# A change to a kernel

A Trainium2 kernel in Tile. Each change is traced through the code before it is run; then its result is given, and at the end why.

## The inputs

From the reference program:

~~~python
D_MODEL = 2048
BATCH = 1
SEQ = 256
DEPTH = 1
CHUNK = 64
HEAD_DIM = 128
D_MIX = D_MODEL
W_A = 6 * HEAD_DIM
W_B = 6 * HEAD_DIM
N_POOL_GROUPS = 4
POOL_WINDOWS = (2, 4, 8, 16)
G_C = HEAD_DIM
W_C = N_POOL_GROUPS * G_C
D_IN_TOT = 3 * W_A + 2 * W_B + W_C
K_SHORT = 3
K_CONFORMER = 31
K_FFN = 3
D_FF = 5632
RMS_EPS = 1e-6
LN_EPS = 1e-5
kernel_name = "hybrid_conv_pool_streaming_trunk"
_drawn_inputs = setup_inputs
def setup_inputs(seed: int = 0) -> dict:
    key = jax.random.key(seed)
    ks = jax.random.split(key, 20)
    f32 = jnp.float32
    nrm = lambda k, shape, scale: jax.random.normal(k, shape, f32) * scale
    gain = lambda k, shape: 1.0 + 0.05 * jax.random.normal(k, shape, f32)
    return {
        "x": jax.random.normal(ks[0], (BATCH, SEQ, D_MODEL), f32),
        "norm_mix_pre": gain(ks[1], (DEPTH, D_MODEL)),
        "norm_mix_post": gain(ks[2], (DEPTH, D_MODEL)),
        "norm_ffn_pre": gain(ks[3], (DEPTH, D_MODEL)),
        "norm_ffn_post": gain(ks[4], (DEPTH, D_MODEL)),
        "w_in": nrm(ks[5], (DEPTH, D_MODEL, D_IN_TOT), D_MODEL ** -0.5),
        "conv_a_w": nrm(ks[6], (DEPTH, K_SHORT, W_A), K_SHORT ** -0.5),
        "conv_b_w": nrm(ks[7], (DEPTH, K_CONFORMER, W_B), K_CONFORMER ** -0.5),
        "conv_b_bias": nrm(ks[8], (DEPTH, W_B), 0.01),
        "ln_b_gain": gain(ks[9], (DEPTH, W_B)),
        "ln_b_bias": nrm(ks[10], (DEPTH, W_B), 0.01),
        "pool_w": nrm(ks[11], (DEPTH, N_POOL_GROUPS, G_C, G_C), G_C ** -0.5),
        "pool_scale": 1.0 + 0.1 * jax.random.normal(ks[12], (DEPTH, W_C), f32),
        "w_out": nrm(ks[13], (DEPTH, D_MIX, D_MODEL), D_MIX ** -0.5),
        "w_up": nrm(ks[14], (DEPTH, D_MODEL, 2 * D_FF), D_MODEL ** -0.5),
        "conv_ffn_w": nrm(ks[15], (DEPTH, K_FFN, 2 * D_FF), K_FFN ** -0.5),
        "conv_ffn_bias": nrm(ks[16], (DEPTH, 2 * D_FF), 0.01),
        "w_down": nrm(ks[17], (DEPTH, D_FF, D_MODEL), D_FF ** -0.5),
    }
def setup_inputs(seed=0):
    import zlib
    import numpy as np
    out = dict(_drawn_inputs(seed))
    spreads = {}
    factors = {'conv_b_bias': 6.861, 'ln_b_gain': 2.693, 'ln_b_bias': 22.232, 'conv_ffn_bias': 6.916}
    for name, (base, spread) in spreads.items():
        noise = np.random.default_rng([zlib.crc32(name.encode()), seed]).standard_normal(out[name].shape)
        drawn = base * np.exp(spread * noise) if base else spread * noise
        out[name] = __import__('jax').numpy.asarray(drawn.astype(out[name].dtype))
    for name, factor in factors.items():
        out[name] = (out[name] * factor).astype(out[name].dtype)
    return out
~~~

## The kernel

This version passes the check below.

~~~python
from contextlib import ExitStack
import concourse.bass as bass
import concourse.tile as tile
from concourse import mybir
from concourse.masks import make_identity
from concourse._compat import with_exitstack
F32 = mybir.dt.float32
F32R = mybir.dt.float32r
BF16 = mybir.dt.bfloat16
AF = mybir.ActivationFunctionType
ALU = mybir.AluOpType
P = 128
T = 256
D = 2048
KD = D // P
N_HEADS = 6
N_POOL = 4
K_B = 31
KF = 44
RMS_EPS = 1e-6
LN_EPS = 1e-5
WINDOWS = (2, 4, 8, 16)
_FIELDS = [
    ("g_mix", KD), ("g_post", KD), ("g_ffn", KD), ("ca", 3 * N_HEADS), ("cb", K_B * N_HEADS),
    ("cbb", N_HEADS), ("lng", N_HEADS), ("lnb", N_HEADS), ("ps", N_POOL), ("cf", 3 * 2 * KF),
    ("cfb", 2 * KF),
]
_AT, _n = {}, 0
for _name, _w in _FIELDS:
    _AT[_name] = _n
    _n += _w
NV = _n
GROUP_IN, GROUP_UP = 4, 8
IN_PAIRS = (
    [("head", i, (18 + i, 24 + i)) for i in range(N_HEADS)]
    + [("pool", g, (30 + g, 31 + g)) for g in range(0, N_POOL, 2)]
    + [
        x
        for i in range(0, N_HEADS, 2)
        for x in (
            ("cv", i, (6 + i, 12 + i)),
            ("cv", i + 1, (7 + i, 13 + i)),
            ("b", i, (i, i + 1)),
        )
    ]
)
IN_ORDER = [m for _, _, pair in IN_PAIRS for m in pair]
OUT_ORDER = [12, 13, 14, 15] + list(range(0, 12))
FREE = 10
OUT_TILES = (
    [(k, m) for k in range(FREE) for m in range(8)]
    + [(k, m) for k in range(FREE) for m in range(8, 12)]
    + [(k, m) for g in (0, 4, 8) for k in range(FREE, KD) for m in range(g, g + 4)]
    + [(k, m) for m in range(12, KD) for k in range(KD)]
)
UP_ORDER = [x for j in range(KF) for x in (j, KF + j)]
NATURAL = list(range(KF))
PAD = 8
AHEAD = 4
SLOT, SPLIT, TAP = 11.2, 4.9, 1.65
LOAD = {"head": 2.8, "pool": 3.2, "cv": 3.2, "b": 2.8}
@with_exitstack
def trunk_kernel(ctx: ExitStack, tc, xt, xr, vec, g_row, pool_w, w_in, w_out, w_up, w_down, out):
    nc = tc.nc
    const = ctx.enter_context(tc.tile_pool(name="const", bufs=1))
    units = ctx.enter_context(tc.tile_pool(name="units", bufs=5))
    psum = ctx.enter_context(tc.tile_pool(name="psum", bufs=3, space=bass.MemoryType.PSUM))
    psmall = ctx.enter_context(tc.tile_pool(name="psmall", bufs=2, space=bass.MemoryType.PSUM))
    stat = ctx.enter_context(tc.tile_pool(name="stat", bufs=2))
    stream = (
        [w_in[i] for i in range(68)]
        + [w_out[i] for i in range(32)]
        + [w_up[i] for i in range(176)]
        + [w_down[i] for i in range(88)]
    )
    raws, parts = {}, {}
    pinned, loading = [True], [True]
    def pin(ins, where=pinned):
        if where[0]:
            tc.keep_in_program_order(ins)
        return ins
    class InOrder:
        def __init__(self, engine):
            self.engine = engine
        def __getattr__(self, name):
            issue = getattr(self.engine, name)
            return lambda *a, **kw: pin(issue(*a, **kw))
    tensor, vector, scalar, gpsimd = (
        InOrder(e) for e in (nc.tensor, nc.vector, nc.scalar, nc.gpsimd)
    )
    def cut(pieces):
        n = 1024 // pieces
        return [slice(c * n, (c + 1) * n) for c in range(pieces)]
    def load(i, pieces=1):
        raws[i] = units.tile([P, 1024], F32, tag="raw", bufs=4, name=f"raw{i}")
        for s in cut(pieces):
            pin(nc.sync.dma_start(raws[i][:, s], stream[i][:, s]), loading)
    def split_hi(i, pieces=1, ahead=None):
        if i not in raws:
            load(i)
        hi = units.tile([P, 1024 + PAD], F32R, tag="whi", name=f"whi{i}")[:, :1024]
        lo = units.tile([P, 1024 + PAD], F32R, tag="wlo", name=f"wlo{i}")[:, :1024]
        parts[i] = (hi, lo)
        for j, s in enumerate(cut(pieces)):
            if ahead:
                ahead(j)
            pin(nc.scalar.activation(hi[:, s], raws[i][:, s], AF.Copy))
    def split_lo(i, pieces=1, ahead=None):
        raw = raws.pop(i)
        hi, lo = parts[i]
        for j, s in enumerate(cut(pieces)):
            if ahead:
                ahead(j)
            pin(nc.vector.tensor_tensor(
                lo[:, s], raw[:, s], hi[:, s].bitcast(F32), ALU.subtract
            ))
    done = [0]
    def ahead(i, fn=None):
        todo = range(done[0], min(i + AHEAD + 1, len(stream)))
        done[0] = max(done[0], todo.stop)
        for j in todo:
            split_hi(j)
            if fn:
                fn()
                fn = None
            split_lo(j)
        if fn:
            fn()
    background, late, waiting = [], [], []
    clock, closed, credit = [0], [False], [0.0]
    def work(cost, fn):
        background.append((cost, fn))
    def later(n, fn, cost=0):
        late.append((clock[0] + n, fn, cost))
    def begin(u):
        clock[0] += 1
        credit[0] = min(credit[0], TAP) + SLOT - SPLIT
        due = [e for e in late if e[0] <= clock[0]]
        for e in due:
            late.remove(e)
            credit[0] -= e[2]
            e[1]()
        ahead(u)
        while waiting:
            evacuate = waiting.pop(0)
            credit[0] -= evacuate[0]
            evacuate[1]()
        while background and not closed[0] and credit[0] >= background[0][0]:
            cost, fn = background.pop(0)
            credit[0] -= cost
            fn()
    def finish_background():
        while background or late:
            while background and not closed[0]:
                background.pop(0)[1]()
            if late:
                late.pop(0)[1]()
    xT = const.tile([P, KD, T], F32, name="xT")
    vec_sb = const.tile([P, NV], F32, name="vec_sb")
    n_first = 3 * KD
    def load_x(k, n):
        src = xt[k // 4][:, (k % 4) * T : (k % 4 + n) * T]
        pin(nc.sync.dma_start(xT[:, k : k + n].rearrange("p k t -> p (k t)"), src), loading)
    load_x(0, 2)
    scalar.dma_start(vec_sb[:, :n_first], vec[:, :n_first])
    load(0, 2)
    for c in range(1, 4):
        load_x(2 * c, 2)
        load(c)
    idle = const.tile([P, P], BF16, name="idle")
    vector.memset(idle, 0.0)
    table = const.tile([P, 1], F32, name="table")
    scalar.activation(table, idle[:, :1], AF.Copy)
    def banks(name):
        return psum.tile([P, 2, 512], F32, tag="mm", name=name)
    def keep_busy(n):
        warm = banks("warm")[:, 0]
        for _ in range(n):
            tc.keep_in_program_order(
                tensor.matmul(
                    warm, idle, idle[:, None, :].to_broadcast([P, 4, P]), start=True, stop=True
                )
            )
    keep_busy(10)
    def v(name, i):
        return vec_sb[:, _AT[name] + i : _AT[name] + i + 1]
    ones = const.tile([P, P], F32, name="ones")
    gpsimd.memset(ones, 1.0)
    ident = const.tile([P, P], F32, name="ident")
    make_identity(nc, ident)
    mhalf = const.tile([P, 2], F32, name="mhalf")
    gpsimd.memset(mhalf, -0.5)
    def rsqrt(ssq, n, count, eps, name):
        m = stat.tile([P, n], F32, tag=f"m{n}", name=f"m_{name}")
        pin(nc.vector.tensor_scalar(m, ssq, 1.0 / count, eps, ALU.mult, ALU.add))
        r = stat.tile([P, n], F32, tag=f"r{n}", name=f"r_{name}")
        gpsimd.tensor_tensor(r, m, mhalf[:, :n], ALU.pow)
        return r
    def squares_by_token(parts_, name):
        ps = psmall.tile([P, 512], F32, tag="small", name=f"ss_{name}")
        cols = [(t, o) for t in parts_ for o in range(0, t.shape[-1], T)]
        for h in range(2):
            for n, (t, o) in enumerate(cols):
                tensor.matmul(
                    ps[:, h : h + 1], t[:, o + h * P : o + (h + 1) * P], ones[:, :1],
                    start=(n == 0), stop=(n == len(cols) - 1),
                )
        return ps[:, :2]
    def token_rsqrt(parts_, count, eps, name):
        return rsqrt(squares_by_token(parts_, name), 2, count, eps, name)
    def over_partitions(r, name):
        ps = psmall.tile([P, 512], F32, tag="small", name=f"bc_{name}")
        for h in range(2):
            tensor.matmul(
                ps[:, h * P : (h + 1) * P], r[:, h : h + 1].to_broadcast([P, P]), ident,
                start=True, stop=True,
            )
        return ps[:, :T]
    def product(ps, w_hi, w_lo, h, opens, last, part=None):
        terms = [(0, w_hi, h[:, 0]), (1, w_hi, h[:, 1]), (2, w_lo, h[:, 0])]
        if part is not None:
            terms = terms[part : part + 1]
        for n, w, x in terms:
            tensor.matmul(
                ps, w, x, start=opens and n == 0, stop=last and n == 2, skip_group_check=True
            )
    def wide_product(ps, w_hi, w_lo, h, opens, last):
        def by_lo():
            tensor.matmul(ps[:, :T], w_lo, h[:, 0], start=False, stop=False)
        if last:
            by_lo()
        tensor.matmul(ps, w_hi, h, start=opens, stop=last)
        if not last:
            by_lo()
    def mm_column(u0, ps, ht, order=NATURAL, wide=False):
        for h in range(2):
            begin(u0 + h)
            whi, wlo = parts.pop(u0 + h)
            for kk in range(8):
                k = 8 * h + kk
                c = slice(kk * P, (kk + 1) * P)
                args = (whi[:, c], wlo[:, c], ht[:, order[k]], k == 0, k == KD - 1)
                if wide:
                    wide_product(ps, *args)
                else:
                    product(ps[:, :T], *args)
    def mm_pair(u0, name, ht, order=NATURAL, wide=False):
        ps = banks(name)
        mm_column(u0, ps[:, 0], ht, order, wide)
        mm_column(u0 + 2, ps[:, 1], ht, order, wide)
        return ps if wide else ps[:, :, :T]
    def mm_group(u0, name, ht, n, before, order=NATURAL):
        pss = []
        for m in range(n // 4):
            ps = banks(f"{name}{m}")
            pss += [ps[:, j].rearrange("p (j t) -> p j t", j=2) for j in range(2)]
        rows = 8 // n
        for u in range(KD // rows):
            for kk in range(rows):
                before(rows * u + kk)
            begin(u0 + u)
            whi, wlo = parts.pop(u0 + u)
            for kk in range(rows):
                k = rows * u + kk
                for part in range(3):
                    for m in range(n):
                        c = slice((kk * n + m) * P, (kk * n + m + 1) * P)
                        product(
                            pss[m // 2][:, m % 2], whi[:, c], wlo[:, c], ht[:, order[k]],
                            k == 0 and m % 2 == 0, k == KD - 1, part,
                        )
        return pss
    def padded(pool, name, **kw):
        t = pool.tile([P, KD, 2 * T + PAD], F32R, name=name, **kw)
        return t[:, :, : 2 * T].rearrange("p k (j t) -> p k j t", j=2)
    def twice(t):
        return t[:, None, :].to_broadcast([P, 2, T])
    with tc.tile_pool(name="mix", bufs=1) as mix, tc.tile_pool(name="mixt", bufs=2) as mixt:
        h1 = padded(const, "h1", tag="ht")
        stats = {}
        yo = mix.tile([P, KD, T], F32, name="yo")
        x_rows = yo.rearrange("p k t -> p (k t)")
        sq_x = stat.tile([P, 2, 2], F32, tag="sq_x", bufs=1, name="sq_x")
        def load_rows(j):
            c = slice(j * 1024, (j + 1) * 1024)
            pin(nc.sync.dma_start(x_rows[:, c], xr[:, c]), loading)
        def square_rows(j):
            c = slice(j * 1024, (j + 1) * 1024)
            scalar.activation(
                x_rows[:, c], x_rows[:, c], AF.Square,
                accum_out=sq_x[:, j // 2, j % 2 : j % 2 + 1],
            )
        def make_hi(k, ht, gain):
            pin(nc.scalar.activation(ht[:, k, 0], xT[:, k], AF.Copy, scale=v(gain, k)))
        def make_lo(k, ht, gain):
            pin(nc.vector.scalar_tensor_tensor(
                ht[:, k, 1], xT[:, k], v(gain, k), ht[:, k, 0].bitcast(F32),
                ALU.mult, ALU.subtract,
            ))
        def step(n):
            ks = (2 * n, 2 * n + 1)
            if n > 3:
                load_x(2 * n, 2)
            if n:
                for k in ks:
                    make_hi(k, h1, "g_mix")
                split_hi(n, 2 if n < 3 else 1)
                for k in ks:
                    make_lo(k, h1, "g_mix")
                split_lo(n, 2 if n < 3 else 1)
            else:
                split_hi(0, 2, ahead=lambda j: make_hi(j, h1, "g_mix"))
                split_lo(0, 2, ahead=lambda j: make_lo(j, h1, "g_mix"))
            if n > 3:
                load_rows(n - 4)
            for j in {5: (0,), 6: (1,), 7: (2, 3)}.get(n, ()):
                square_rows(j)
            done[0] = n + 1
        def scales_a():
            total = stat.tile([P, 2], F32, tag="m2", name="ss_x")
            vector.tensor_reduce(total, sq_x, mybir.AxisListType.X, ALU.add)
            stats["rx"] = rsqrt(total, 2, D, RMS_EPS, "x")
        def start(k):
            if k % 2 == 0:
                for n in range(done[0], min(k // 2 + AHEAD + 1, KD // 2)):
                    step(n)
            if k == 8:
                later(2, scales_a)
                later(6, lambda: token_scales())
            if k == 12:
                pin(nc.sync.dma_start(vec_sb[:, n_first:], vec[:, n_first:]), loading)
        first = mm_group(0, "in", h1, GROUP_IN, start)
        edge = mix.tile([P, N_POOL, 16], F32, name="edge")
        for g, w in enumerate(WINDOWS):
            for t in range(w - 1):
                gpsimd.memset(edge[:, g, t : t + 1], float(w) / (t + 1))
        pw_sb = mix.tile([P, N_POOL, P], F32, name="pw_sb")
        pin(nc.sync.dma_start(pw_sb, pool_w.rearrange("g c d -> c g d")), loading)
        loading[0] = False
        y_t = padded(mix, "y_t")
        glu6 = mix.tile([P, N_HEADS, T], F32, name="glu6")
        acc6 = mix.tile([P, N_HEADS, 2, T], F32, name="acc6")
        totals = [mix.tile([P, T], F32, name=f"lnt{j}") for j in range(2)]
        def token_scales():
            bc = over_partitions(stats["rx"], "x")
            r_bc = mix.tile([P, T], F32, name="r_bc")
            scalar.activation(r_bc, bc, AF.Copy)
            rr_bc = mix.tile([P, T], F32, name="rr_bc")
            scalar.activation(rr_bc, bc, AF.Square)
            stats["r"], stats["rr"] = r_bc, rr_bc
        def keep_hi(k, y):
            scalar.activation(y_t[:, k, 0], y, AF.Copy)
        def keep_lo(k, y):
            vector.tensor_tensor(y_t[:, k, 1], y, y_t[:, k, 0].bitcast(F32), ALU.subtract)
        def keep(k, y):
            keep_hi(k, y)
            keep_lo(k, y)
        def tmp(name):
            return mixt.tile([P, T], F32, tag="t", bufs=7, name=name)
        heads = {}
        def head_glu(i, ps):
            vg = mixt.tile([P, 2, T], F32, tag="vg", name=f"vg{i}")
            vector.tensor_tensor(vg, ps, twice(stats["r"]), ALU.mult)
            scalar.activation(vg[:, 1], vg[:, 1], AF.Sigmoid)
            glu = glu6[:, i]
            gpsimd.tensor_tensor(glu, vg[:, 0], vg[:, 1], ALU.mult)
            acc = [acc6[:, i, j] for j in range(2)]
            cb = lambda s: v("cb", (K_B - 1 - s) * N_HEADS + i)
            def open_():
                scalar.activation(
                    acc[0], glu, AF.Identity, scale=cb(0), bias=v("cbb", i)
                )
                scalar.activation(acc[1], glu, AF.Copy, scale=cb(1))
            def tap(s):
                a, o = acc[s % 2], s - s % 2
                vector.scalar_tensor_tensor(
                    a[:, o:], glu[:, : T - o], cb(s), a[:, o:], ALU.mult, ALU.add
                )
            def close():
                gpsimd.tensor_tensor(
                    acc[0][:, 1:], acc[0][:, 1:], acc[1][:, : T - 1], ALU.add
                )
                if i:
                    a = heads[0][0] if i == 1 else totals[0]
                    gpsimd.tensor_tensor(totals[0], a, acc[0], ALU.add)
            heads[i] = acc
            def enqueue():
                work(0, open_)
                for s in range(2, K_B):
                    work(TAP, lambda s=s: tap(s))
                work(0, close)
            later(1, enqueue)
        def layer_norm():
            acc = [heads[i][0] for i in range(N_HEADS)]
            sq = [heads[i][1] for i in range(N_HEADS)]
            tot = totals
            def mean():
                closed[0] = True
                later(5, mean_product)
            def mean_product():
                ps = psmall.tile([P, 512], F32, tag="small", name="ln_mean")
                tensor.matmul(ps[:, :T], ones, tot[0], start=True, stop=True)
                mu = mix.tile([P, T], F32, name="mu")
                scalar.activation(mu, ps[:, :T], AF.Copy, scale=1.0 / (N_HEADS * P))
                stats["mu"] = mu
                closed[0] = False
            def centre(i):
                vector.tensor_tensor(acc[i], acc[i], stats["mu"], ALU.subtract)
                scalar.activation(sq[i], acc[i], AF.Square)
                if i:
                    a = sq[0] if i == 1 else tot[1]
                    gpsimd.tensor_tensor(tot[1], a, sq[i], ALU.add)
            def variance():
                closed[0] = True
                later(3, variance_product)
            def variance_product():
                stats["rl"] = token_rsqrt([tot[1]], N_HEADS * P, LN_EPS, "ln")
                later(1, spread)
            def spread():
                stats["ln"] = over_partitions(stats["rl"], "ln")
                closed[0] = False
            def finish(i):
                if i < N_HEADS:
                    vector.tensor_tensor(acc[i], acc[i], stats["ln"], ALU.mult)
                    scalar.activation(
                        acc[i], acc[i], AF.Silu, scale=v("lng", i), bias=v("lnb", i)
                    )
                    keep_hi(N_HEADS + i, acc[i])
                if i:
                    keep_lo(N_HEADS + i - 1, acc[i - 1])
            work(0, mean)
            for i in range(N_HEADS):
                work(TAP, lambda i=i: centre(i))
            work(0, variance)
            for i in range(N_HEADS + 1):
                work(2 * TAP, lambda i=i: finish(i))
        def pool_group(g, u):
            w = WINDOWS[g]
            pad = 16
            up = mixt.tile([P, pad + T], F32, tag="up", name=f"up{g}")
            gpsimd.memset(up[:, :pad], 0.0)
            vector.tensor_tensor(up[:, pad:], u, stats["r"], ALU.mult)
            s, step, at = up, 1, 0
            while step < w:
                n = mixt.tile([P, pad + T], F32, tag="t", bufs=7, name=f"win{g}_{step}")
                at += step
                gpsimd.tensor_tensor(
                    n[:, at:], s[:, at:], s[:, at - step : pad + T - step], ALU.add
                )
                s, step = n, 2 * step
            def close():
                vector.tensor_tensor(
                    s[:, pad : pad + w - 1], s[:, pad : pad + w - 1], edge[:, g, : w - 1],
                    ALU.mult,
                )
                pooled = tmp(f"pooled{g}")
                vector.scalar_tensor_tensor(
                    pooled, s[:, pad:], 1.0 / w, up[:, pad:], ALU.mult, ALU.subtract
                )
                later(4, lambda: product(pooled), 2)
            def product(pooled):
                ps = psmall.tile([P, 512], F32, tag="small", name=f"pool{g}")
                tensor.matmul(ps[:, :T], pw_sb[:, g], pooled, start=True, stop=True)
                k = 2 * N_HEADS + g
                scalar.activation(y_t[:, k, 0], ps[:, :T], AF.Copy, scale=v("ps", g))
                vector.scalar_tensor_tensor(
                    y_t[:, k, 1], ps[:, :T], v("ps", g), y_t[:, k, 0].bitcast(F32),
                    ALU.mult, ALU.subtract,
                )
            later(3, close, 3)
        def short_conv(i, ps):
            ca = lambda k: v("ca", k * N_HEADS + i)
            cv = tmp(f"cv{i}")
            vector.tensor_tensor(cv, ps[:, 0], stats["rr"], ALU.mult)
            vector.tensor_tensor(cv, ps[:, 1], cv, ALU.mult)
            a = tmp(f"sa{i}")
            scalar.activation(a, cv, AF.Copy, scale=ca(2))
            stats[f"a{i}"] = a
            def taps():
                for s in (1, 2):
                    vector.scalar_tensor_tensor(
                        a[:, s:], cv[:, : T - s], ca(2 - s), a[:, s:], ALU.mult, ALU.add
                    )
            later(1, taps, 2 * TAP)
        def short_gate(i, ps):
            br = mixt.tile([P, 2, T], F32, tag="vg", name=f"br{i}")
            vector.tensor_tensor(br, ps, twice(stats["r"]), ALU.mult)
            for j in range(2):
                gpsimd.tensor_tensor(br[:, j], br[:, j], stats.pop(f"a{i + j}"), ALU.mult)
            later(2, lambda: [keep(i + j, br[:, j]) for j in range(2)], 2 * TAP)
        def evacuate(kind, i, ps):
            if kind == "head":
                head_glu(i, ps)
                if i == N_HEADS - 1:
                    later(1, layer_norm)
            elif kind == "pool":
                for j in range(2):
                    pool_group(i + j, ps[:, j])
            elif kind == "cv":
                short_conv(i, ps)
            else:
                short_gate(i, ps)
        def wait_for(kind, i, ps):
            waiting.append((LOAD[kind], lambda: evacuate(kind, i, ps)))
        u0 = 8
        for (kind, i, _), ps in zip(IN_PAIRS, first):
            later(2, lambda kind=kind, i=i, ps=ps: wait_for(kind, i, ps))
        for kind, i, _ in IN_PAIRS[GROUP_IN // 2 :]:
            ps = mm_pair(u0, f"in_{kind}{i}", h1)
            u0 += 4
            wait_for(kind, i, ps)
        sum_y = mix.tile([P, 2, T], F32, tag="sum", name="sum_y")
        last_sq = mix.tile([P, T], F32, name="last_sq")
        gx, gy = [mix.tile([P, T], F32, name=f"first_{n}") for n in "xy"]
        def gains_of_first():
            scalar.activation(gx, xT[:, 0], AF.Copy, scale=v("g_ffn", 0))
            scalar.activation(gy, yo[:, 0], AF.Copy, scale=v("g_ffn", 0))
        def out_tiles(m, ps, n=2):
            sq = sum_y
            if m:
                sq = mixt.tile([P, 2, T], F32, tag="sq", name=f"sqy{m}")
            scalar.activation(sq[:, :n], ps[:, :n], AF.Square)
            if m:
                gpsimd.tensor_tensor(sum_y[:, :n], sum_y[:, :n], sq[:, :n], ALU.add)
            for j in range(n):
                scalar.activation(
                    yo[:, m + j], ps[:, j], AF.Copy, scale=v("g_post", m + j)
                )
        def most_squares():
            m = stat.tile([P, 2], F32, tag="m2y", name="m_y15")
            vector.tensor_scalar(
                m, squares_by_token([sum_y.rearrange("p j t -> p (j t)")], "y15"),
                1.0 / D, RMS_EPS, ALU.mult, ALU.add,
            )
            stats["m_y"] = m
        halves = {}
        def out_bank(m):
            if m in halves:
                return
            n = {0: 4, 4: 4, 8: 4, 12: 2, 14: 1, 15: 1}[m]
            ps = banks(f"o{m}").rearrange("p b (j t) -> p (b j) t", j=2)
            for j in range(n):
                halves[m + j] = ps[:, j : j + 1]
                if j % 2 == 0 and n > 1:
                    halves[m + j, m + j + 1] = ps[:, j : j + 2]
        for n in range(0, len(OUT_TILES), 8):
            if OUT_TILES[n][0] == FREE:
                finish_background()
            begin(u0)
            whi, wlo = parts.pop(u0)
            for j, (k, m) in enumerate(OUT_TILES[n : n + 8]):
                if k == 0 and m not in halves:
                    out_bank(m)
                c = slice(j * P, (j + 1) * P)
                product(
                    halves[m][:, 0], whi[:, c], wlo[:, c], y_t[:, OUT_ORDER[k]],
                    k == 0 and (m % 2 == 0 or m == KD - 1), k == KD - 1,
                )
                if k == KD - 1 and m % 2 and m < KD - 2:
                    later(1, lambda m=m: out_tiles(m - 1, halves[m - 1, m]))
                elif k == KD - 1 and m == KD - 2:
                    later(1, lambda m=m: out_tiles(m, halves[m], 1))
                    later(1, gains_of_first)
                    later(2, most_squares)
            u0 += 1
        last = halves[KD - 1][:, 0]
        pin(nc.scalar.activation(last_sq, last, AF.Square))
        m_y = stat.tile([P, 2], F32, tag="m2", name="m_y")
        ps = squares_by_token([last_sq], "y")
        pin(nc.vector.scalar_tensor_tensor(
            m_y, ps, 1.0 / D, stats["m_y"], ALU.mult, ALU.add
        ))
        r = stat.tile([P, 2], F32, tag="r2", name="r_y")
        gpsimd.tensor_tensor(r, m_y, mhalf, ALU.pow)
        keep_busy(5)
        r_y = over_partitions(r, "y")
        keep_busy(4)
        ahead(u0)
        pin(nc.scalar.activation(yo[:, KD - 1], last, AF.Copy, scale=v("g_post", KD - 1)))
        h2 = padded(const, "h2", tag="ht")
        sum_2 = const.tile([P, T], F32, name="sum_2")
        def scale_y(kg, ks=None):
            ks = ks or slice(2 * kg, 2 * kg + 2)
            r = r_y[:, None, :].to_broadcast([P, ks.stop - ks.start, T])
            pin(nc.vector.tensor_tensor(yo[:, ks], yo[:, ks], r, ALU.mult))
        def add_x(kg, ks=None):
            ks = ks or slice(2 * kg, 2 * kg + 2)
            vector.tensor_tensor(xT[:, ks], xT[:, ks], yo[:, ks], ALU.add)
            for k in range(ks.start, ks.stop):
                if k:
                    make_hi(k, h2, "g_ffn")
        def first_row():
            vector.tensor_tensor(gy, gy, r_y, ALU.mult)
            vector.tensor_tensor(h2[:, 0, 0], gx, gy, ALU.add)
            vector.tensor_tensor(gx, gx, gy, ALU.add)
            vector.tensor_tensor(h2[:, 0, 1], gx, h2[:, 0, 0].bitcast(F32), ALU.subtract)
        def parts_of(kg):
            for k in (2 * kg, 2 * kg + 1):
                make_lo(k, h2, "g_ffn")
        def weave(k):
            ahead(u0 + k, lambda: elementwise(k))
        def elementwise(k):
            kg, odd = divmod(k, 2)
            if k == 0:
                first_row()
                for j in (1, 0):
                    scale_y(0, slice(j, j + 1))
                    add_x(0, slice(j, j + 1))
                make_lo(1, h2, "g_ffn")
            if not odd:
                if kg < 7:
                    scale_y(kg + 1)
                    add_x(kg + 1)
            else:
                if kg < 7:
                    parts_of(kg + 1)
                sq = mixt.tile([P, 2, T], F32, tag="sq", name=f"sq2{kg}")
                pin(nc.scalar.activation(sq, xT[:, 2 * kg : 2 * kg + 2], AF.Square))
                for j in range(2):
                    a = (sq[:, 0], sum_2)[kg > 0]
                    if kg or j:
                        gpsimd.tensor_tensor(sum_2, a, sq[:, j], ALU.add)
        first = mm_group(u0, "up", h2, GROUP_UP, weave)
        u0 += 16
    with tc.tile_pool(name="ffn", bufs=1) as ffn, tc.tile_pool(name="ffnt", bufs=2) as ffnt:
        g_hi = ffn.tile([P, KF, T], F32R, name="g_hi")
        g_lo = ffn.tile([P, KF, T], F32R, name="g_lo")
        r2_bc = ffn.tile([P, T], F32, name="r2_bc")
        def scales():
            r_2 = token_rsqrt([sum_2], D, RMS_EPS, "x2")
            later(1, lambda: spread(r_2))
            for i, n in enumerate((1, 2, 4, 6)):
                later(n, lambda i=i: gate(i, first[i]))
        def spread(r_2):
            bc = over_partitions(r_2, "x2")
            pinned[0] = False
            nc.scalar.activation(r2_bc, bc, AF.Copy)
        later(2, scales)
        blocks = {}
        def transpose_blocks(c):
            t = units.tile([P, 4, T], F32, tag="raw", bufs=4, name=f"blocks{c}")
            blocks[c] = t
            tc.keep_in_program_order(nc.vector.transpose(
                t.rearrange("p k t -> p (k t)"),
                xT[:, 4 * c : 4 * c + 4].rearrange("p k t -> p (k t)"),
            ))
        def move_blocks(c, a):
            for b in range(4):
                src = blocks[c].rearrange("p k (h t) -> p (k h) t", h=2)
                dst = xT[:, 4 * c : 4 * c + 4].rearrange("p k (h t) -> p (k h) t", h=2)
                nc.sync.dma_start(
                    dst[32 * b : 32 * b + 32, :, 32 * a : 32 * a + 32],
                    src[32 * a : 32 * a + 32, :, 32 * b : 32 * b + 32],
                )
        def conv3(u, m, name):
            cf = lambda k: v("cf", k * 2 * KF + m)
            a = ffnt.tile([P, T], F32, tag=name, name=f"{name}{m}")
            nc.scalar.activation(a, u, AF.Identity, scale=cf(2), bias=v("cfb", m))
            for s in (1, 2):
                nc.vector.scalar_tensor_tensor(
                    a[:, s:], u[:, : T - s], cf(2 - s), a[:, s:], ALU.mult, ALU.add
                )
            return a
        def gate(j, ps):
            u = ffnt.tile([P, 2, T], F32, tag="u", name=f"u{j}")
            if ps.shape[-1] == T:
                nc.vector.tensor_tensor(u, ps, twice(r2_bc), ALU.mult)
            else:
                nc.scalar.activation(u, ps[:, :, T:], AF.Copy)
                nc.vector.tensor_tensor(u, ps[:, :, :T], u, ALU.add)
                nc.vector.tensor_tensor(u, u, twice(r2_bc), ALU.mult)
            a = conv3(u[:, 0], j, "cg")
            nc.scalar.activation(a, a, AF.Silu)
            b = conv3(u[:, 1], KF + j, "cv")
            nc.gpsimd.tensor_tensor(a, a, b, ALU.mult)
            nc.scalar.activation(g_hi[:, j], a, AF.Copy)
            nc.vector.tensor_tensor(g_lo[:, j], a, g_hi[:, j].bitcast(F32), ALU.subtract)
        n_first = GROUP_UP // 2
        for j in range(n_first, KF):
            ps = mm_pair(u0, f"gv{j}", h2, wide=True)
            u0 += 4
            if j == n_first:
                later(5, lambda ps=ps: gate(n_first, ps))
            elif j == n_first + 1:
                later(2, lambda ps=ps: gate(n_first + 1, ps))
            else:
                gate(j, ps)
            if 8 <= j < 32:
                c, at = divmod(j - 8, 6)
                if at == 0:
                    transpose_blocks(c)
                elif at < 5:
                    move_blocks(c, at - 1)
        tail_sb = const.tile([P, 4, D], F32, tag="ht", name="tail_sb")
        yg = [tail_sb[:, h] for h in range(2)]
        g_post, junk = tail_sb[:, 2], tail_sb[:, 3]
        nc.scalar.dma_start(g_post, g_row.to_broadcast([P, D]))
        ssq = [stat.tile([P, 4], F32, name=f"ssq{h}", tag=f"ssq{h}") for h in range(2)]
        def mm_rows(u, kg, pss, halves=(0, 1)):
            ahead(u)
            whi, wlo = parts[u]
            for j in range(2):
                k = 2 * kg + j
                w1, w2 = whi[:, j * 512 : (j + 1) * 512], wlo[:, j * 512 : (j + 1) * 512]
                for h in halves:
                    s = slice(h * P, (h + 1) * P)
                    nc.tensor.matmul(pss[h], g_hi[:, k, s], w1, start=(k == 0), stop=False)
                    nc.tensor.matmul(pss[h], g_hi[:, k, s], w2, start=False, stop=False)
                    nc.tensor.matmul(pss[h], g_lo[:, k, s], w1, start=False, stop=(k == KF - 1))
        def square_block(nb, h, ps):
            c = slice(nb * 512, (nb + 1) * 512)
            nc.scalar.activation(
                junk[:, c], ps, AF.Square, accum_out=ssq[h][:, nb : nb + 1]
            )
        def gain_block(nb, h, ps):
            c = slice(nb * 512, (nb + 1) * 512)
            nc.vector.tensor_tensor(yg[h][:, c], ps, g_post[:, c], ALU.mult)
        n_kg = KF // 2
        tail = 4
        for nb in range(4):
            pair = banks(f"d{nb}")
            ps = [pair[:, 0], (banks(f"d{nb}b") if nb == 3 else pair)[:, 1]]
            for kg in range(n_kg - (tail if nb == 3 else 0)):
                mm_rows(u0 + nb * n_kg + kg, kg, ps)
            if nb < 3:
                for h in range(2):
                    square_block(nb, h, ps[h])
                    gain_block(nb, h, ps[h])
        mean3 = []
        for h in range(2):
            s = stat.tile([P, 1], F32, tag="s1", name=f"s{h}")
            nc.vector.tensor_reduce(s, ssq[h][:, :3], mybir.AxisListType.X, ALU.add)
            m = stat.tile([P, 1], F32, tag="m3", name=f"mean3{h}")
            nc.vector.tensor_scalar(m, s, 1.0 / D, RMS_EPS, ALU.mult, ALU.add)
            mean3.append(m)
        def x2(h, k, n):
            return xT[:, k : k + n, h * P : (h + 1) * P]
        def by_tile(t):
            return t.rearrange("p (k c) -> p k c", c=P)
        def rows(h, k, n):
            return out[h * P : (h + 1) * P, k * P : (k + n) * P]
        def add_up(h, k, n, r):
            c = slice(k * P, (k + n) * P)
            y = by_tile(yg[h][:, c])
            nc.vector.scalar_tensor_tensor(y, y, r, x2(h, k, n), ALU.mult, ALU.add)
            nc.sync.dma_start(rows(h, k, n), yg[h][:, c])
        diag = stat.tile([P, P], F32, tag="diag", bufs=1, name="diag")
        for h in range(2):
            for kg in range(n_kg - tail, n_kg):
                mm_rows(u0 + 3 * n_kg + kg, kg, ps, (h,))
            by_te = ((11, 3), (14, 2)) if h else ()
            sums = []
            for k, n in by_te:
                t = psmall.tile([P, 512], F32, tag="small", name=f"sum{k}")[:, : n * P]
                nc.tensor.matmul(by_tile(t), ident, x2(h, k, n), start=True, stop=False)
                sums.append(t)
            square_block(3, h, ps[h])
            m = stat.tile([P, 1], F32, tag="m1", name=f"m_f{h}")
            nc.vector.tensor_scalar(
                m, ssq[h][:, 3:4], 1.0 / D, mean3[h], ALU.mult, ALU.add
            )
            r = stat.tile([P, 1], F32, tag="r1", name=f"r_f{h}")
            nc.gpsimd.tensor_tensor(r, m, mhalf[:, :1], ALU.pow)
            gain_block(3, h, ps[h])
            if h:
                nc.scalar.activation(diag, ident, AF.Copy, scale=r)
            for k, n in ((0, 2), (2, 4), (6, 5)) if h else ((0, 4), (4, 4), (8, 4), (12, 4)):
                add_up(h, k, n, r)
            for (k, n), t in zip(by_te, sums):
                c = slice(k * P, (k + n) * P)
                nc.tensor.matmul(t, diag, yg[h][:, c], start=False, stop=True)
                nc.scalar.activation(yg[h][:, c], t, AF.Copy)
            if h:
                nc.scalar.dma_start(rows(h, 11, 5), yg[h][:, 11 * P :])
def _lay_out(np, i):
    f = np.ascontiguousarray
    x = i["x"].reshape(T, D)
    xt = f(x.reshape(T, 4, 4, P).transpose(1, 3, 2, 0).reshape(4, P, 4 * T))
    cols = lambda a, n: a.reshape(-1, n, P).transpose(2, 0, 1).reshape(P, -1)
    vec = f(np.concatenate([
        cols(i["norm_mix_pre"][0], KD), cols(i["norm_mix_post"][0], KD),
        cols(i["norm_ffn_pre"][0], KD), cols(i["conv_a_w"][0], N_HEADS),
        cols(i["conv_b_w"][0], N_HEADS), cols(i["conv_b_bias"][0], N_HEADS),
        cols(i["ln_b_gain"][0], N_HEADS), cols(i["ln_b_bias"][0], N_HEADS),
        cols(i["pool_scale"][0], N_POOL), cols(i["conv_ffn_w"][0], 2 * KF),
        cols(i["conv_ffn_bias"][0], 2 * KF),
    ], axis=1))
    def by_columns(w, order, group):
        t = w.reshape(KD, P, -1, P)
        n = 8 // group
        head = t[:, :, order[:group]].reshape(KD // n, n, P, group, P).transpose(0, 2, 1, 3, 4)
        tail = t[:, :, order[group:]].reshape(2, 8, P, -1, P).transpose(3, 0, 2, 1, 4)
        return f(np.concatenate([head.reshape(-1, P, 1024), tail.reshape(-1, P, 1024)]))
    def by_tiles(w, tiles, rows):
        t = w.reshape(KD, P, KD, P)
        t = np.stack([t[rows[k], :, m] for k, m in tiles])
        return f(t.reshape(-1, 8, P, P).transpose(0, 2, 1, 3).reshape(-1, P, 1024))
    w_down = i["w_down"][0].reshape(KF // 2, 2, P, 4, 512).transpose(3, 0, 2, 1, 4)
    return {
        "xt": xt, "xr": f(x.reshape(2, P, D).transpose(1, 0, 2).reshape(P, 2 * D)), "vec": vec, "g_row": f(i["norm_ffn_post"]), "pool_w": f(i["pool_w"][0]),
        "w_in": by_columns(i["w_in"][0], IN_ORDER, GROUP_IN),
        "w_out": by_tiles(i["w_out"][0], OUT_TILES, OUT_ORDER),
        "w_up": by_columns(i["w_up"][0], UP_ORDER, GROUP_UP),
        "w_down": f(w_down.reshape(88, P, 1024)),
    }
def kernel(**inputs):
    import numpy as np
    import concourse.bacc as bacc
    from concourse.bass_utils import run_bass_kernel_spmd as run
    laid = _lay_out(np, {k: np.asarray(a) for k, a in inputs.items()})
    nc = bacc.Bacc("TRN2", target_bir_lowering=False, num_devices=1)
    args, arrays = [], {}
    for name, a in laid.items():
        arrays[f"in_{name}"] = a
        args.append(nc.dram_tensor(f"in_{name}", a.shape, mybir.dt.from_np(a.dtype), kind="ExternalInput").ap())
    args.append(nc.dram_tensor("out_0", (T, D), F32, kind="ExternalOutput").ap())
    with tile.TileContext(nc, schedule_with_timeline_sim=True) as tc:
        trunk_kernel(tc, *args)
    r = run(nc, [arrays], core_ids=[0])
    return np.asarray(r.results[0]["out_0"]).reshape(1, T, D)
~~~

## The check

Each version is built for the chip and then run in the instruction-level simulator with its race detector on. The run must end, and the outputs must be finite and agree with the reference within bounds. A version can fail by a data race, a semaphore race, a deadlock, NaN or inf, wrong values, a read of memory that it has not written, or a refusal by the build. The simulator fills memory that was never written with NaN and refuses most reads of bytes that still belong to an earlier tile. Tile gives a tile its slot at its first write; tiles of one tag take their slots in the order in which the code first writes them, while other ready work may be reordered; a deadlock over slots is found when the kernel is built.

## Change 1, to the kernel above

~~~diff
--- before.py
+++ after.py
@@ -249,11 +249,14 @@
         mm_column(u0, ps[:, 0], ht, order, wide)
         mm_column(u0 + 2, ps[:, 1], ht, order, wide)
         return ps if wide else ps[:, :, :T]
-    def mm_group(u0, name, ht, n, before, order=NATURAL):
-        pss = []
-        for m in range(n // 4):
-            ps = banks(f"{name}{m}")
-            pss += [ps[:, j].rearrange("p (j t) -> p j t", j=2) for j in range(2)]
+    def pairs_of_columns(name):
+        ps = banks(name)
+        return [ps[:, j].rearrange("p (j t) -> p j t", j=2) for j in range(2)]
+    def mm_group(u0, name, ht, n, before, order=NATURAL, begun=()):
+        pss = list(begun)
+        while len(pss) < n // 2:
+            pss += pairs_of_columns(f"{name}{len(pss) // 2}")
+        n_begun = 2 * len(begun)
         rows = 8 // n
         for u in range(KD // rows):
             for kk in range(rows):
@@ -263,7 +266,7 @@
             for kk in range(rows):
                 k = rows * u + kk
                 for part in range(3):
-                    for m in range(n):
+                    for m in range(0 if k else n_begun, n):
                         c = slice((kk * n + m) * P, (kk * n + m + 1) * P)
                         product(
                             pss[m // 2][:, m % 2], whi[:, c], wlo[:, c], ht[:, order[k]],
@@ -511,10 +514,15 @@
             wait_for(kind, i, ps)
         sum_y = mix.tile([P, 2, T], F32, tag="sum", name="sum_y")
         last_sq = mix.tile([P, T], F32, name="last_sq")
-        gx, gy = [mix.tile([P, T], F32, name=f"first_{n}") for n in "xy"]
+        gained = [[mix.tile([P, T], F32, name=f"first_{n}{k}") for n in "xy"] for k in range(2)]
+        gained_parts = [mix.tile([P, 2, T], F32R, name=f"parts_{n}") for n in "xy"]
         def gains_of_first():
-            scalar.activation(gx, xT[:, 0], AF.Copy, scale=v("g_ffn", 0))
-            scalar.activation(gy, yo[:, 0], AF.Copy, scale=v("g_ffn", 0))
+            for k in range(2):
+                for t, src in zip(gained[k], (xT, yo)):
+                    scalar.activation(t, src[:, k], AF.Copy, scale=v("g_ffn", k))
+            for t, g in zip(gained_parts, gained[0]):
+                scalar.activation(t[:, 0], g, AF.Copy)
+                vector.tensor_tensor(t[:, 1], g, t[:, 0].bitcast(F32), ALU.subtract)
         def out_tiles(m, ps, n=2):
             sq = sum_y
             if m:
@@ -526,13 +534,8 @@
                 scalar.activation(
                     yo[:, m + j], ps[:, j], AF.Copy, scale=v("g_post", m + j)
                 )
-        def most_squares():
-            m = stat.tile([P, 2], F32, tag="m2y", name="m_y15")
-            vector.tensor_scalar(
-                m, squares_by_token([sum_y.rearrange("p j t -> p (j t)")], "y15"),
-                1.0 / D, RMS_EPS, ALU.mult, ALU.add,
-            )
-            stats["m_y"] = m
+        def add_halves():
+            gpsimd.tensor_tensor(sum_y[:, 0], sum_y[:, 0], sum_y[:, 1], ALU.add)
         halves = {}
         def out_bank(m):
             if m in halves:
@@ -560,24 +563,29 @@
                     later(1, lambda m=m: out_tiles(m - 1, halves[m - 1, m]))
                 elif k == KD - 1 and m == KD - 2:
                     later(1, lambda m=m: out_tiles(m, halves[m], 1))
+                    later(1, add_halves)
                     later(1, gains_of_first)
-                    later(2, most_squares)
             u0 += 1
         last = halves[KD - 1][:, 0]
         pin(nc.scalar.activation(last_sq, last, AF.Square))
+        ps = squares_by_token([sum_y[:, 0], last_sq], "y")
         m_y = stat.tile([P, 2], F32, tag="m2", name="m_y")
-        ps = squares_by_token([last_sq], "y")
-        pin(nc.vector.scalar_tensor_tensor(
-            m_y, ps, 1.0 / D, stats["m_y"], ALU.mult, ALU.add
-        ))
+        pin(nc.vector.tensor_scalar(m_y, ps, 1.0 / D, RMS_EPS, ALU.mult, ALU.add))
         r = stat.tile([P, 2], F32, tag="r2", name="r_y")
         gpsimd.tensor_tensor(r, m_y, mhalf, ALU.pow)
-        keep_busy(5)
+        by_y, begun = pairs_of_columns("by_y"), pairs_of_columns("up0")
+        def first_products(pss, act):
+            whi, wlo = parts[u0]
+            for m in range(4):
+                c = slice(m * P, (m + 1) * P)
+                product(pss[m // 2][:, m % 2], whi[:, c], wlo[:, c], act, m % 2 == 0, False)
+        first_products(begun, gained_parts[0])
         r_y = over_partitions(r, "y")
-        keep_busy(4)
+        first_products(by_y, gained_parts[1])
         ahead(u0)
         pin(nc.scalar.activation(yo[:, KD - 1], last, AF.Copy, scale=v("g_post", KD - 1)))
         h2 = padded(const, "h2", tag="ht")
+        ry_first = const.tile([P, 2, 2, T], F32, name="ry_first")
         sum_2 = const.tile([P, T], F32, name="sum_2")
         def scale_y(kg, ks=None):
             ks = ks or slice(2 * kg, 2 * kg + 2)
@@ -586,14 +594,16 @@
         def add_x(kg, ks=None):
             ks = ks or slice(2 * kg, 2 * kg + 2)
             vector.tensor_tensor(xT[:, ks], xT[:, ks], yo[:, ks], ALU.add)
-            for k in range(ks.start, ks.stop):
-                if k:
+            if kg:
+                for k in range(ks.start, ks.stop):
                     make_hi(k, h2, "g_ffn")
-        def first_row():
-            vector.tensor_tensor(gy, gy, r_y, ALU.mult)
-            vector.tensor_tensor(h2[:, 0, 0], gx, gy, ALU.add)
-            vector.tensor_tensor(gx, gx, gy, ALU.add)
-            vector.tensor_tensor(h2[:, 0, 1], gx, h2[:, 0, 0].bitcast(F32), ALU.subtract)
+        def first_rows():
+            for k in range(2):
+                gx, gy = gained[k]
+                vector.tensor_tensor(gy, gy, r_y, ALU.mult)
+                vector.tensor_tensor(h2[:, k, 0], gx, gy, ALU.add)
+                vector.tensor_tensor(gx, gx, gy, ALU.add)
+                vector.tensor_tensor(h2[:, k, 1], gx, h2[:, k, 0].bitcast(F32), ALU.subtract)
         def parts_of(kg):
             for k in (2 * kg, 2 * kg + 1):
                 make_lo(k, h2, "g_ffn")
@@ -602,25 +612,35 @@
         def elementwise(k):
             kg, odd = divmod(k, 2)
             if k == 0:
-                first_row()
-                for j in (1, 0):
-                    scale_y(0, slice(j, j + 1))
-                    add_x(0, slice(j, j + 1))
-                make_lo(1, h2, "g_ffn")
+                first_rows()
             if not odd:
                 if kg < 7:
                     scale_y(kg + 1)
                     add_x(kg + 1)
+                if k == 2:
+                    scale_y(0)
+                    add_x(0)
+                elif k == 4:
+                    for j in range(2):
+                        scalar.activation(ry_first[:, j], by_y[j], AF.Copy)
+                        vector.tensor_tensor(
+                            ry_first[:, j], ry_first[:, j], twice(r_y), ALU.mult
+                        )
             else:
                 if kg < 7:
                     parts_of(kg + 1)
-                sq = mixt.tile([P, 2, T], F32, tag="sq", name=f"sq2{kg}")
-                pin(nc.scalar.activation(sq, xT[:, 2 * kg : 2 * kg + 2], AF.Square))
-                for j in range(2):
-                    a = (sq[:, 0], sum_2)[kg > 0]
-                    if kg or j:
-                        gpsimd.tensor_tensor(sum_2, a, sq[:, j], ALU.add)
-        first = mm_group(u0, "up", h2, GROUP_UP, weave)
+                if kg:
+                    squares(kg)
+                if kg == 1:
+                    squares(0)
+        def squares(kg):
+            sq = mixt.tile([P, 2, T], F32, tag="sq", name=f"sq2{kg}")
+            pin(nc.scalar.activation(sq, xT[:, 2 * kg : 2 * kg + 2], AF.Square))
+            for j in range(2):
+                a = (sq[:, 0], sum_2)[kg != 1 or j > 0]
+                if kg != 1 or j:
+                    gpsimd.tensor_tensor(sum_2, a, sq[:, j], ALU.add)
+        first = mm_group(u0, "up", h2, GROUP_UP, weave, begun=begun)
         u0 += 16
     with tc.tile_pool(name="ffn", bufs=1) as ffn, tc.tile_pool(name="ffnt", bufs=2) as ffnt:
         g_hi = ffn.tile([P, KF, T], F32R, name="g_hi")
@@ -663,7 +683,10 @@
             return a
         def gate(j, ps):
             u = ffnt.tile([P, 2, T], F32, tag="u", name=f"u{j}")
-            if ps.shape[-1] == T:
+            if j < 2:
+                nc.vector.tensor_tensor(u, ps, ry_first[:, j], ALU.add)
+                nc.vector.tensor_tensor(u, u, twice(r2_bc), ALU.mult)
+            elif ps.shape[-1] == T:
                 nc.vector.tensor_tensor(u, ps, twice(r2_bc), ALU.mult)
             else:
                 nc.scalar.activation(u, ps[:, :, T:], AF.Copy)
~~~

### Trace

1. The hunks, in the diff's order.
   - `mm_group`: gains `begun`; `pairs_of_columns` takes a two-bank "mm" PSUM tile; `range(0 if k else n_begun, n)` skips matmuls at k = 0.
   - `gained`, `gained_parts` (pool `mix`): replace `gx`, `gy`. `gains_of_first` now writes rows 0 and 1 and the float32r pairs of row 0.
   - `add_halves` replaces `most_squares`; the stat tag "m2y" goes; `m_y` comes from one `tensor_scalar`.
   - `by_y`, `begun`, `first_products`: replace `keep_busy(5)` and `keep_busy(4)`; they read `parts[u0]`.
   - `ry_first` (pool `const`, [P, 2, 2, T]): written at k = 4, read in `gate` for j < 2.
   - `add_x`, `first_rows`, `elementwise`: row 1 joins row 0; `scale_y(0)` and `add_x(0)` move to k = 2.
   - `squares`: order becomes kg = 1, 0, 2 to 7; the operand choice of the sum into `sum_2` changes.

2. `mm_group` indices. For "up", n = 8 and `begun` has two entries, so `len(pss) < 4` adds `up1` and yields four pairs; `n_begun = 4`. At k = 0 columns 4 to 7 are multiplied, with `m % 2 == 0` opening `up1`'s two banks. At k = 1 and k = 15 all eight run. Columns 0 to 3 at k = 0 come from `first_products(begun, gained_parts[0])`, whose `m % 2 == 0` opens each bank once. For "in", `begun=()` gives 0 and the old loop. The indices agree.

3. PSUM slots. "mm" has three two-bank slots. The last out tiles are `o12`, `o14`, `o15`. First writes are then `up0` (by `first_products(begun, ...)`), `by_y`, `up1`, taking those slots in turn. Is there a cycle? `o15` is read by `last_sq` and the `yo[:, KD - 1]` copy, both issued before `up1`'s first matmul. `by_y` is read at k = 4, before `gv4` needs a slot. Nothing waits in a circle.

4. Is `parts[u0]` present before `ahead(u0)`? `begin(u0 - 1)` called `ahead(u0 - 1)`, which splits through u0 + 3. `first_products` reads without popping, and `begin(u0)` in `mm_group` pops. `ahead(u0)` then adds u0 + 4, giving five live parts in five slots. Present.

5. Arithmetic of the split. `begun` holds the gained x row times W; `by_y` holds the gained y row times W. `ry_first` is `by_y * r_y`, and `gate` adds it before the `r2_bc` factor. r_y varies with token only, along the free dimension, so it passes through the product. Each VectorE instruction here has one PSUM tensor at most: `r_y` with SBUF `ry_first`, then `ps` with SBUF `ry_first`. The Trainium skill's PSUM page permits one such input. `gained[0]` and `[1]` are made from `xT` and `yo` before `scale_y(0)` and `add_x(0)` change them at k = 2.

6. h2 writers. k = 0 and k = 1 read rows 0 and 1, both parts written by `first_rows()` at elementwise(0). Rows 2 and 3 get hi at elementwise(0) and lo at elementwise(1). Rows 14 and 15 get hi at 12 and lo at 13. All precede their matmuls. `add_halves` follows `out_tiles(14)` in the due list, so sum_y[:, 0] has that square; the token sum covers both halves and `last_sq`.

7. The sum of squares. At k = 3, kg = 1: `squares(1)` precedes `squares(0)`. In `squares(1)`, j = 0: `kg != 1 or j` is false, so nothing is issued. j = 1: `(sq[:, 0], sum_2)[kg != 1 or j > 0]` has index `False or True`, so it picks `sum_2`. The instruction is sum_2 = sum_2 + sq[:, 1]. Does anything write `sum_2` earlier? It is made as a fresh const tile, and `squares` is its only writer. So its first access reads unwritten bytes, and sq[:, 0] of kg = 1 (row 2) is never added. Later trips, kg = 0 and kg = 2 to 7, add both j correctly onto that value. This is a certain read of memory never written on any run that reaches it.

8. Space. Growth: `gained` +2,048, `gained_parts` +4,096, `ry_first` +4,096, "m2y" about -64 bytes per partition. The passing total is needed, with small tiles rounded to 32 bytes.
   - const: xT 16,384; vec 2,528 (626 words rounded); idle 256; table 32; ones 512; ident 512; mhalf 32; ht 33,280; sum_2 1,024. Sum 54,560.
   - units: raw 4 x 4,096 = 16,384; whi and wlo 5 x 4,128 each = 41,280. Sum 57,664.
   - stat: about 1,120.
   - mix: yo 16,384; edge 256; pw_sb 2,048; y_t 33,280; glu6 6,144; acc6 12,288; totals 2,048; r_bc and rr_bc 2,048; mu 1,024; sum_y 2,048; last_sq 1,024; gx and gy 2,048. Sum 80,640.
   - mixt: t 7 x 1,088 = 7,616; vg 4,096; up 2,176; sq 4,096. Sum 17,984.
   The total before is 211,968. The Trainium skill's SBUF page gives 224 KiB active and about 208 KiB usable once 16 KiB of descriptor scratch is taken: 212,992 bytes. The passing kernel fits with about 1,024 bytes to spare.

9. After the change: 211,968 + 10,240 - 64 = 222,144 bytes, about 9,150 over 212,992. Could a tag share absorb it? `first_x0`, `first_y0`, `first_x1`, `first_y1`, `parts_x`, `parts_y` and `ry_first` have distinct names and no shared tag, in pools with bufs = 1, so each adds its own slot. The ffn pools (about 99,328) replace mix and mixt (104,768 after growth) only after those close, so the peak is now in the mix phase. Rounding of small tiles moves the sum by a few hundred bytes, not 9 KiB.

10. Weighing. Two faults stand. The space excess is met at build, before any instruction runs, and rests on the 208 KiB figure that the passing total sits just beneath. The unwritten `sum_2` read in step 7 is certain, but is met only if the build finds room, for instance were the scratch not reserved. The forecast is a build refusal for lack of SBUF, with the unwritten read as the next candidate.

Verdict before the run: the build refuses it (chance of passing: 2 in 100).

### Result

The version was refused by the build.

~~~text
ValueError: Not enough space for pool "mixt" with 17.5625 kb per partition, max_allocated=0 in MemoryType.SB. There was 8.46875 kb per partition left
  Pool allocated at kernel.py:281
  line 841, in kernel: trunk_kernel(tc, *args)
~~~

## Trying a fix

Steps 8 to 10 found it. The refused pool "mixt" needs 17.5625 kb (17,984 bytes) and 8.46875 kb (8,672) is left: 9,312 bytes short, near step 9's 9,150. The repair must reuse storage of dead tiles, also mend step 7's read, and keep `ry_first` off the ffn pools' share, which step 9 left unsummed.

~~~diff
--- before.py
+++ after.py
@@ -342,6 +342,6 @@
         loading[0] = False
         y_t = padded(mix, "y_t")
-        glu6 = mix.tile([P, N_HEADS, T], F32, name="glu6")
-        acc6 = mix.tile([P, N_HEADS, 2, T], F32, name="acc6")
+        glu6 = mix.tile([P, N_HEADS, T], F32, tag="glu6", name="glu6")
+        acc6 = mix.tile([P, N_HEADS, 2, T], F32, tag="acc6", name="acc6")
         totals = [mix.tile([P, T], F32, name=f"lnt{j}") for j in range(2)]
         def token_scales():
@@ -515,6 +515,8 @@
         sum_y = mix.tile([P, 2, T], F32, tag="sum", name="sum_y")
         last_sq = mix.tile([P, T], F32, name="last_sq")
-        gained = [[mix.tile([P, T], F32, name=f"first_{n}{k}") for n in "xy"] for k in range(2)]
-        gained_parts = [mix.tile([P, 2, T], F32R, name=f"parts_{n}") for n in "xy"]
+        gained_sb = mix.tile([P, 2, 2, T], F32, tag="glu6", name="gained_sb")
+        gained = [[gained_sb[:, k, n] for n in range(2)] for k in range(2)]
+        parts_sb = mix.tile([P, 2, 2, T], F32R, tag="acc6", name="parts_sb")
+        gained_parts = [parts_sb[:, n] for n in range(2)]
         def gains_of_first():
             for k in range(2):
@@ -586,5 +588,5 @@
         pin(nc.scalar.activation(yo[:, KD - 1], last, AF.Copy, scale=v("g_post", KD - 1)))
         h2 = padded(const, "h2", tag="ht")
-        ry_first = const.tile([P, 2, 2, T], F32, name="ry_first")
+        ry_first = units.tile([P, 2, 2, T], F32, tag="raw", bufs=4, name="ry_first")
         sum_2 = const.tile([P, T], F32, name="sum_2")
         def scale_y(kg, ks=None):
@@ -638,5 +640,5 @@
             pin(nc.scalar.activation(sq, xT[:, 2 * kg : 2 * kg + 2], AF.Square))
             for j in range(2):
-                a = (sq[:, 0], sum_2)[kg != 1 or j > 0]
+                a = (sq[:, 0], sum_2)[kg != 1]
                 if kg != 1 or j:
                     gpsimd.tensor_tensor(sum_2, a, sq[:, j], ALU.add)
~~~

The mix phase drops 12,288 bytes, leaving 2,976 spare. `finish_background` ends the uses of `glu6` and `acc6` before the new tiles' first writes. `ry_first` fits a 4,096-byte "raw" slot and leaves three for weights until `gate(1)`; the ffn phase then needs no extra space. `sum_2` now starts from both squares of kg = 1. Remaining risks are slot waits on "raw" and a check against reading `by_y`, whose products never set `stop`. Chance of passing: 77 in 100.

The patched version passed the check.

The run confirms that the version builds and passes, on the simulator and not on a chip. The patch cures the shortage and keeps the change; it gives up one of four "raw" slots to `ry_first` until `gate(1)`. No run tested the `sum_2` hunk or the move of `ry_first` alone. "which step 9 left unsummed" is false of the ffn pools: step 9 gives "about 99,328"; only the total with const, units and stat is missing.

## Why change 1 failed

The rule that decides is the one the build applies: a pool must fit the SBUF left per partition beside the pools already placed, and, without `offset=`, each tag of a pool adds `bufs` times the bytes of its largest tile. A tile that shares no tag and takes no `offset=` therefore adds all its bytes, even with `bufs=1`.

Before the change `gx` and `gy` were the only gained rows, and no product of the y row had to outlive the mix pools, so the total stayed just inside the limit.

What makes the sharing sound is `finish_background()`, called before the output tiles reach `k == FREE`: the head buffers have had their last use by then.

On a chip. The build refuses this version, so no program exists and nothing reaches a chip.

The trace in hindsight. The forecast was right, by the right cause. Steps 8 and 9 decided it by adding the pools in bytes.

Step 8's "about 1,024 bytes to spare" is false. The room left and the growth of 10,176 bytes imply 864 in the mix phase. By the trace's own sums, mix and mixt took 98,624 before the change and the ffn pools 99,328, so the ffn phase had 704 fewer still, about 160. Step 9's "about 9,150 over" is 160 short for the same reason, a difference that the printed code does not explain.

Those 160 bytes also mean that `ry_first` in `const` would have overfilled the ffn phase once mix fitted, which step 9 does not weigh.

Step 4's "`begin(u0)` in `mm_group` pops" is false as worded: `begin` takes nothing from `parts`; the next line does, `whi, wlo = parts.pop(u0 + u)`. Its conclusion stands.

Step 7's second fault follows from the code but was never run alone. The patched version mends it by indexing with `kg != 1`.

To carry over. When a change adds tiles under new tags, or larger tiles under old ones, to a kernel already near full, add every pool's bytes per partition for each phase and compare with the usable SBUF; the pool named in the refusal may be one that did not grow.
